# A change to a kernel

A Trainium2 kernel in raw Bass. Each change is traced through the code before it is run; then its result is given, and at the end why.

## The inputs

From the reference program:

~~~python
D_MODEL = 1024
BATCH = 1
SEQ = 256
DEPTH = 1
CHUNK = 64
D_CONV = 512
CONV_WIDTH = 31
N_HEADS = 8
HEAD_DIM = 64
D_ATTN = N_HEADS * HEAD_DIM
D_MIX = D_CONV + D_ATTN
Q_BLOCK = 128
D_FF = 2816
EPS = 1e-6
N_IN = 2 * D_CONV + 3 * D_ATTN + N_HEADS
DEPTH_2 = 2
PLE_DIM = 256
N_A_LAYERS = DEPTH_2 // 2
N_B_LAYERS = DEPTH_2 - N_A_LAYERS
GDN_HEADS = 8
GDN_HEAD_DIM = 128
GDN_WIDTH = GDN_HEADS * GDN_HEAD_DIM
CONV_WIDTH_2 = 4
GDN_CHUNK = 64
SB_HEADS = 8
SB_HEAD_DIM = 128
SB_WIDTH = SB_HEADS * SB_HEAD_DIM
SB_BLOCK = 128
FFN_HIDDEN = -(-8 * D_MODEL // (3 * 256)) * 256
_drawn_inputs = setup_inputs
def setup_inputs(seed=0):
    out = dict(first_inputs(seed))
    for name, value in second_inputs(seed + 1).items():
        if name != "x":
            out[name + "_2"] = value
    return out
def setup_inputs(seed=0):
    import zlib
    import numpy as np
    out = dict(_drawn_inputs(seed))
    spreads = {}
    factors = {'conv_ln_b': 4.036,
     'ffn2_norm': 3.006,
     'ln_mix_2': 3.091,
     'ln_ffn_2': 3.456,
     'ln_ple_2': 8.0,
     'gdn_norm_2': 5.851,
     'kv_norm_2': 5.529,
     'k_norm_2': 8.0,
     'sb_q_norm_2': 8.0}
    for name, (base, spread) in spreads.items():
        noise = np.random.default_rng([zlib.crc32(name.encode()), seed]).standard_normal(out[name].shape)
        drawn = base * np.exp(spread * noise) if base else spread * noise
        out[name] = __import__('jax').numpy.asarray(drawn.astype(out[name].dtype))
    for name, factor in factors.items():
        out[name] = (out[name] * factor).astype(out[name].dtype)
    return out
~~~

## The kernel

This version passes the check below. Parts that the changes do not touch are left out, as marked.

~~~python
from contextlib import ExitStack
import math
import concourse.bass as bass
from concourse import mybir
F32 = mybir.dt.float32
F32R = mybir.dt.float32r
I32 = mybir.dt.int32
ALU = mybir.AluOpType
ACT = mybir.ActivationFunctionType
AX_X = mybir.AxisListType.X
P = 128
EPS = 1e-6
BIG = 1e30
SIGN = -(1 << 31)
def build_program(nc, a, out):
# ... lines 16 to 26 left out
    H2 = a["gdn_a_log_2"].shape[1]
    HG = H2 // 4
    W4 = a["gdn_conv_2"].shape[1]
    PAD4 = W4 - 1
    QKV = 3 * H2
    PLE = a["p_2"].shape[3]
    RAW, SPLIT = 4, 4
    WARM = 11
    PE_TAPS = 7
    EARLY = 8
    SLOT = 4 * 512
    slots, first = [], {}
    BESIDE = NBLK - 2
    def stream_gate_up(name, w, ple=None):
        first[name] = len(slots)
        v = w.rearrange("(k p) (g n) -> p k g n", p=P, g=2)
        for j in range(NBLK):
            if ple is not None and j == BESIDE:
                stream_wide(f"ple_p{ple}", a["ple_w_proj_2"][ple])
            for h in range(2):
                slots.append([(("k", k), v[:, 4 * h + k, :, j * 256:(j + 1) * 256]) for k in range(4)])
    def stream_blocks(name, w, blocks):
        first[name] = len(slots)
        v = w.rearrange("(k p) n -> p k n", p=P)
        for c in blocks:
            for h in range(2):
                slots.append([(("rows", 4), v[:, 4 * h:4 * h + 4, c * 512:(c + 1) * 512])])
    def stream_pairs(name, w):
        first[name] = len(slots)
        v = w[:, 0:2 * DC].rearrange("(k p) (g n) -> p k g n", p=P, g=2)
        for m in range(2):
            for h in range(2):
                slots.append([(("k", k), v[:, 4 * h + k, :, m * 256:(m + 1) * 256]) for k in range(4)])
    def stream_wide(name, w, pairs=None):
        first[name] = len(slots)
# ... lines 62 to 68 stand in the diff
        for s in range(KF // 2):
            slots.append([(("rows", 2), v[:, 2 * s:2 * s + 2, :])])
            if s in SEVEN:
                slots.append([])
    stream_gate_up("up0", a["ffn1_w13"][0])
    stream_down("down0", a["ffn1_w2"][0])
    stream_pairs("mix", a["w_in"][0])
    stream_blocks("mix_qkv", a["w_in"][0], (2, 3, 4))
    MIX_PAIRS = (2, 3, 0, 1)
    stream_wide("mix_out", a["w_out"][0], MIX_PAIRS)
    stream_gate_up("up1", a["ffn2_w13"][0])
    stream_down("down1", a["ffn2_w2"][0])
    stream_blocks("gdn", a["gdn_w_in_2"][0], (6, 0, 1, 2, 3, 4, 5, 7))
    stream_wide("gdn_out", a["gdn_w_out_2"][0])
    stream_gate_up("up2", a["ffn_w_in_2"][0], 0)
    stream_down("down2", a["ffn_w_out_2"][0])
    stream_wide("ple_g0", a["ple_w_gate_2"][0])
    stream_blocks("kv", a["w_kv_2"], (0, 1))
    stream_blocks("sbq", a["sb_w_q_2"][0], (0, 1))
    stream_blocks("sbv", a["w_kv_2"], (2, 3))
    stream_wide("sb_out", a["sb_w_out_2"][0])
    stream_gate_up("up3", a["ffn_w_in_2"][1], 1)
    stream_down("down3", a["ffn_w_out_2"][1])
    stream_wide("ple_g1", a["ple_w_gate_2"][1])
    NSLOT = len(slots)
    def up_slot(f, j):
        return first[f"up{f}"] + 2 * j + (1 if f >= 2 and j >= BESIDE else 0)
    WIDE = ["down0", "mix_out", "down1", "gdn_out", "down2", "ple_g0", "sb_out", "down3", "ple_g1"]
    wide_slots = {n: KF // 2 + len(SEVEN) if n[:4] == "down" else KD // 2 for n in WIDE}
    pair_at = {s + sum(x < s for x in SEVEN): s for s in range(KF // 2)}
    seven_at = {s + sum(x < s for x in SEVEN): m for m, s in enumerate(SEVEN)}
    SEVEN_SLOTS = [first[f"down{f}"] + i for f in range(4) for i in sorted(seven_at)]
    COMBINED = [w + 1 for w in SEVEN_SLOTS]
    NORM = [a["ffn1_norm"][0], a["mix_norm"][0], a["ffn2_norm"][0], a["final_norm"], a["ln_mix_2"][0],
            a["ln_ffn_2"][0], a["ln_ple_2"][0], a["kv_norm_2"], a["ln_mix_2"][1], a["ln_ffn_2"][1],
# ... lines 104 to 110 left out
    with ExitStack() as ctx:
# ... lines 112 to 114 left out
        def sem(name):
            if name not in made:
                made[name] = ctx.enter_context(nc.semaphore(name))
            return made[name]
# ... lines 119 to 126 left out
        def once(name):
            engine, names = next((engine, names) for engine, names in ONCE.items() if name in names)
            return sem(engine), names.index(name) + 1
        bank = [ctx.enter_context(nc.psum_tensor(f"bank{i}", [P, 512], F32)) for i in range(8)]
        sb("front", [P, 96])
        raw = [sb(f"raw{i}", [P, SLOT]) for i in range(RAW)]
# ... lines 133 to 183 left out
        hThi, hTlo, hnat, hblk, hraw, h_all, h_sum, p_in, pThi, pTlo, pp, row_tap, row_tap4 = region(
            [("hThi", [P, NBLK, 4, P], F32R), ("hTlo", [P, NBLK, 4, P], F32R),
             ("hnat", [P, 2, NT, 256], F32), ("hblk", [P, 2, 4, P], F32), ("hraw", [P, 2, 4, P], F32),
             ("h_all", [P, 4, P], F32), ("h_sum", [P, 2, 4, P], F32)],
# ... lines 188 to 191 left out
        sum_hi, sum_lo = (x[:].rearrange("p (m a) (b c) -> p m (a b) c", a=2, c=P) for x in (xThi, xTlo))
# ... lines 193 to 257 left out
        raw_in = [sem(f"raw_in{i}") for i in range(RAW)]
        w_hi, w_half, w_lo, w_used = sem("w_hi"), sem("w_half"), sem("w_lo"), sem("w_used")
        def out_bank(t, h):
            return bank[(6, 7, 2, 3)[2 * t + h]]
        arrived, total = [], [0] * RAW
        for w, pieces in enumerate(slots):
            if w >= 2:
                total[w % RAW] += 16 * len(pieces)
            arrived.append(total[w % RAW])
        def ahead(follows):
            return {"up1": 3, "up2": 3, "up3": 3, "ple_g0": 4, "kv": 4, "ple_g1": 4}.get(follows, 2)
        FIRST, PIECES = 2, 4
        def split_done(w, piece=PIECES - 1):
            return PIECES * w + piece + 1 if w < FIRST else w + 1 + FIRST * (PIECES - 1)
        HALVED = sorted(first[x] + i for x in ("mix", "up1", "gdn", "up2", "ple_g0", "kv", "up3", "ple_g1")
                        for i in range(1, ahead(x)))
        def half_split(w):
            return (w_half, HALVED.index(w) + 1) if w in HALVED else (w_lo, split_done(w))
        def piece_in(w, k):
            return sem(f"first_in{PIECES * w + k}")
        def turn(name):
            return TURN.index(name)
# ... lines 280 to 302 left out
        def _(sp):
# ... lines 304 to 319 left out
            for w, pieces in enumerate(slots):
# ... lines 321 to 337 left out
                if w == RAW:
                    load_consts()
                if w == first["mix"] + 8:
                    sp.wait_ge(w_used, first["mix"])
                    for i, name in enumerate(("conv_ln_g", "conv_ln_b", "out_norm_conv")):
                        sp.dma_start(ln_row[:, i, :], a[name][0].partition_broadcast(P)).then_inc(sem("m_rows"), 16)
                if w - RAW in rows_out:
                    n = block_of(*rows_out[w - RAW])
# ... lines 346 to 349 left out
                if w - RAW in cols_in:
                    n = block_of(*cols_in[w - RAW])
# ... lines 352 to 357 left out
                if w >= RAW:
                    sp.wait_ge(w_lo, split_done(w - RAW))
                dst = raw[w % RAW]
                for (kind, k), src in pieces:
# ... lines 362 to 365 left out
                    sp.dma_start(view, src).then_inc(piece_in(w, k) if w < FIRST else raw_in[w % RAW], 16)
# ... lines 367 to 372 left out
        def wait_wide(eng, m, t, b):
# ... lines 374 to 377 left out
            else:
                eng.wait_ge(w_used, first[WIDE[m]] + wide_slots[WIDE[m]])
        @block.scalar
        def _(act):
            split_to = [FIRST]
            steps = [0]
            def step(ins):
                steps[0] += 1
                ins.then_inc(sem("act_step"), 1)
                act.wait_ge(sem("act_step"), steps[0])
            def split(n):
                while split_to[0] < min(n, NSLOT):
                    w = split_to[0]
                    act.wait_ge(raw_in[w % RAW], arrived[w])
                    if w in COMBINED:
                        act.wait_ge(sem("seven_w"), COMBINED.index(w) + 1)
                    if w >= SPLIT:
                        act.wait_ge(w_used, w - SPLIT + 1)
                    c = slice(512 if w in SEVEN_SLOTS else 0, SLOT)
                    act.activation(whi[w % SPLIT][:, c], raw[w % RAW][:, c], ACT.Copy).then_inc(w_hi, 1)
# ... lines 398 to 442 left out
            def ffn(f):
# ... lines 444 to 447 left out
                                   ACT.Copy).then_inc(sem("ffn_hi"), 1)
                for j in range(NBLK):
                    s = up_slot(f, j)
                    beside = f >= 2 and j == BESIDE
                    if f >= 2 and j == BESIDE - 2:
                        act.wait_ge(sem("p_T"), f - 1)
                        act.activation(pThi[:].rearrange("p k t -> p (k t)"), bank[6][:], ACT.Copy).then_inc(sem("p_hi"), 1)
                    if beside:
                        e = first[f"ple_p{f - 2}"]
                        split(e + SPLIT)
                        for t in range(NT):
                            act.wait_ge(*((sem("pp_mm0"), f - 1) if t == 0 else (w_used, e + 1)))
                            for h in range(2):
                                ins = act.activation(pp[:, t, h * 512:(h + 1) * 512], bank[6 + h][:], ACT.Copy)
                            ins.then_inc(sem("pp_in"), 1)
                            if t == 0:
                                hidden_hi(j - 2)
                    split(s + (0 if j == 0 else 1) + SPLIT)
                    for t in range(NT):
                        if t == 0:
                            act.wait_ge(sem("ffn_mm0"), NBLK * f + j + 1)
                        else:
                            split(s + 1 + SPLIT)
                            act.wait_ge(w_used, s + 2)
                        if f or j >= 2:
                            act.wait_ge(sem("ffn_blk"), NBLK * f + j - 1)
                        act.activation(hnat[:, j % 2, t, :], bank[2 * (j % 2) + t][:, 0:256],
                                       ACT.Silu).then_inc(sem("ffn_silu"), 1)
                    split(s + 2 + SPLIT)
                    if j >= 2 and not beside:
                        hidden_hi(j - 2)
                    if f == 0 and j == 4:
                        act.wait_ge(sem("consts_in"), 16 * N_LOADS)
                        act.activation(narrow_m[:, :, 0, :], narrow[:, :, 0:H1], ACT.Copy)
# ... lines 482 to 497 stand in the diff
                act.wait_ge(w_used, s + 2)
                for t in range(NT):
                    ins = act.activation(a_nat[:, t, :], bank[t][:], ACT.Copy)
                ins.then_inc(did("m_a"), 1)
                act.wait_ge(*once("m_flx"))
                act.activation(flT[:], bank[6][0:2 * H1, 0:SEQ], ACT.Copy).then_inc(did("m_flT"), 1)
                act.preload_act_table(ACT.Sigmoid)
                def gate(m):
                    return act.activation(gs[:, 2 * m:2 * m + 2, :].rearrange("p c t -> p (c t)"), bank[1 + 2 * m][:], ACT.Sigmoid)
                act.wait_ge(*once("m_aT"))
                gate(0).then_inc(did("m_sig0"), 1)
                split(s + 2 + SPLIT)
                split(s + 3 + SPLIT)
                act.wait_ge(w_used, s + 4)
                gate(1).then_inc(did("m_sig1"), 1)
                split(s + 4 + SPLIT)
                act.wait_ge(*once("m_z"))
                step(act.activation(zfe[:], zfe[:], ACT.Exp))
                act.activation(zfe[:], zfe[:], ACT.Ln, bias=1.0).then_inc(did("m_ln"), 1)
                split(s + 6 + SPLIT)
                act.wait_ge(*once("m_minus"))
                for i in range(2):
                    for r in range(2):
                        rows = slice(r * D1, (r + 1) * D1)
                        ins = act.activation(qz[rows, 4 * i + r:4 * i + r + 3:2, :],
                                             bank[4 + i][rows, :].rearrange("p (c t) -> p c t", c=2), ACT.Copy, scale=D1 ** -0.5)
                ins.then_inc(did("m_q"), 1)
                act.wait_ge(*once("m_cum"))
                z6 = bank[6][:, 288:288 + NT * H1].rearrange("p (t j r) -> p t j r", t=NT, r=2)
                act.activation(cumx[:, :, :, 0], z6[:, :, :, 1], ACT.Copy)
                act.activation(cumx[:, :, :, D1], z6[:, :, :, 0], ACT.Copy).then_inc(did("m_cum_in"), 1)
                split(s + 7 + SPLIT)
                act.activation(ident_r[:], ident[:], ACT.Copy)
                act.activation(mask_r[:], mask1[:], ACT.Copy)
# ... lines 532 to 547 left out
                act.wait_ge(w_used, s + 10)
# ... lines 549 to 599 left out
            def mixer2():
                s = first["gdn"]
                split(s + 1 + SPLIT)
                act.wait_ge(w_used, s + 2)
# ... lines 604 to 624 left out
                for b in range(6):
# ... lines 626 to 640 left out
                    act.wait_ge(w_used, s + 2 * b + 2)
# ... lines 642 to 661 left out
                    if b == 5:
                        decay(UNITS)
                        decay(UNITS + 1)
                        act.wait_ge(w_used, s + 14)
# ... lines 666 to 722 left out
            def embed(i, m_before, n):
                norm(n, m_before, f"ple_g{i}")
                m = WIDE.index(f"ple_g{i}")
# ... lines 726 to 731 left out
            def mixer3(gate):
# ... lines 733 to 770 left out
                norm(7, WIDE.index("ple_g0"), "kv", before=gate)
                split(s + 1 + SPLIT)
                turn_hi("n8", 0, xThi2)
                act.wait_ge(w_used, s + 2)
# ... lines 775 to 779 left out
                act.wait_ge(w_used, s + 4)
# ... lines 781 to 783 left out
                act.wait_ge(w_used, s + 6)
# ... lines 785 to 790 left out
                act.wait_ge(w_used, s + 8)
# ... lines 792 to 799 left out
                act.wait_ge(w_used, s + 10)
# ... lines 801 to 808 left out
                act.wait_ge(w_used, s + 12)
# ... lines 810 to 817 left out
            def piece_hi(w, k):
                c = slice(k * 512, (k + 1) * 512)
                act.wait_ge(piece_in(w, k), 16)
                act.activation(whi[w][:, c], raw[w][:, c], ACT.Copy).then_inc(w_hi, 1)
# ... lines 822 to 860 left out
        def _(pool):
            steps = [0]
            def step(ins):
                steps[0] += 1
                ins.then_inc(sem("pool_step"), 1)
                pool.wait_ge(sem("pool_step"), steps[0])
# ... lines 867 to 905 left out
            def mixer1():
                norm(1)
                pool.wait_ge(w_used, first["mix"])
# ... lines 909 to 926 left out
            def mixer2():
# ... lines 928 to 936 left out
                pool.wait_ge(w_used, first["gdn"])
# ... lines 938 to 941 left out
                all_ones = ones[64:, :].unsqueeze(1).broadcast_to([64, 4, P])
                step(pool.tensor_tensor(rows_of[64:], all_ones, all_ones, ALU.subtract))
                pool.memset(u4[:, :, 0:PAD4], 0.0).then_inc(did("g_zero"), 1)
                pool.memset(maskT[:], 0.0)
                pool.memset(same8[:], 1.0)
                pool.memset(S[0:NU], 0.0)
                step(pool.memset(lvl[:], 1.0))
                for c in range(8):
                    pool.memset(inv8[:, c, :, c:c + 1], 1.0)
                v = same8[:].rearrange("p (i j) -> p i j", j=8)
                step(select(v, ALU.is_ge, 0.0, 0, [[-8, 16], [0, 8]], 1))
                select(v, ALU.is_ge, 0.0, 7, [[8, 16], [0, 8]], -1)
                select(maskT[:], ALU.is_ge, -BIG, 0, [[1, P]], -1)
                views = [lvl[:, l - 3, :].rearrange("p (i j) -> p i j", j=2 ** l) for l in range(3, 6)]
                for i, v in enumerate(views):
                    b = 2 ** (i + 3)
                    ins = select(v, ALU.is_ge, 0.0, -b, [[-2 * b, 64 // b], [0, b]], 1)
                step(ins)
                for i, v in enumerate(views):
                    b = 2 ** (i + 3)
                    ins = select(v, ALU.is_ge, 0.0, 2 * b - 1, [[2 * b, 64 // b], [0, b]], -1)
                ins.then_inc(did("g_masks"), 1)
                pool.wait_ge(*once("g_zero"))
                for t in range(NT):
                    root(ors[:, t, :], oms[:, t, :], oss[:, t, :], P, ("g_oss", "g_ors"), t + 1)
            def mixer3():
                norm(7)
                pool.wait_ge(w_used, first["kv"])
                pool.memset(masks[:, BANNED:NOTHING + 1], 0.0)
                step(pool.memset(masks[:, NEG_TRI:NEG_ONE + 1], -1.0))
                select(masks[:, BANNED], ALU.is_ge, -BIG, -1, [[1, P]], -1)
                select(masks[:, NEG_TRI], ALU.is_ge, 0.0, 0, [[-1, P]], 1).then_inc(did("s_masks"), 1)
                for i in range(2):
                    for b in range(2):
# ... lines 976 to 984 stand in the diff
                    step(pool.tensor_tensor(h_all[:], hThi[:, s].bitcast(F32), hTlo[:, s].bitcast(F32), ALU.add))
                    if n >= 2:
                        pool.wait_ge(sem("seven_lo"), n - 1)
                    v = h_sum[:, m % 2]
                    pool.tensor_tensor(v[:, S3], h_all[:, 2], h_all[:, 0], ALU.subtract)
# ... lines 990 to 995 stand in the diff
            norm(2)
            hidden_sums(1)
            mixer2()
            norm(5)
            hidden_sums(2)
            norm(6)
            mixer3()
            norm(9)
            hidden_sums(3)
            norm(10)
        @block.vector
        def _(dve):
            split_to = [FIRST]
            steps = [0]
            def step(ins):
                steps[0] += 1
# ... lines 1012 to 1022 stand in the diff
                while split_to[0] < min(n, NSLOT):
                    w = split_to[0]
                    if w in SEVEN_SLOTS:
                        combine(w)
                    dve.wait_ge(w_hi, split_done(w))
                    if w in HALVED:
                        c = slice(0, SLOT // 2)
                        dve.tensor_tensor(wlo[w % SPLIT][:, c], raw[w % RAW][:, c], whi[w % SPLIT][:, c].bitcast(F32),
                                          ALU.subtract).then_inc(w_half, 1)
                    c = slice(SLOT // 2 if w in HALVED else 512 if w in SEVEN_SLOTS else 0, SLOT)
                    dve.tensor_tensor(wlo[w % SPLIT][:, c], raw[w % RAW][:, c], whi[w % SPLIT][:, c].bitcast(F32),
                                      ALU.subtract).then_inc(w_lo, 1)
                    split_to[0] += 1
            def norm_scale(n, t):
                if n == 8:
                    dve.wait_ge(sem("turn_T"), 4 * turn("n7") + 2 * t + 2)
                else:
                    dve.wait_ge(sem("norm_rstd"), nth(n, t))
                c = 2 * (7 if n == 8 else n) + t
                dve.wait_ge(sem(f"gain_in{n % 2}"), 16 * (n // 2 + 1))
                if n == FINAL + 1:
                    dve.wait_ge(sem("final_x"), t + 1)
                for b in range(2):
                    part = slice(b * 512, (b + 1) * 512)
                    dve.scalar_tensor_tensor(out=xs[:, t, part], in0=X[:, t, part], scalar=rstd[:, c:c + 1], in1=gain[n % 2][:, part],
                                             op0=ALU.mult, op1=ALU.mult).then_inc(sem("turn_in"), 1)
            def turn_lo(name, t, hi=None, lo=None):
                hi, lo = hi or xThi, lo or xTlo
                for b in range(2):
                    dve.wait_ge(sem("turn_hi"), 4 * turn(name) + 2 * t + b + 1)
                    part = (slice(None), slice(4 * b, 4 * b + 4), slice(t * P, (t + 1) * P))
                    dve.tensor_tensor(lo[part], bank[4 + b][:].rearrange("p (k c) -> p k c", k=4),
                                      hi[part].bitcast(F32), ALU.subtract).then_inc(sem("turn_lo"), 1)
            def norm(n, follows, hi=None, lo=None, before=None):
# ... lines 1057 to 1067 left out
            def residual(name, scale):
                m = WIDE.index(name)
# ... lines 1070 to 1079 left out
            def shared_sums(done, scale):
# ... lines 1081 to 1086 left out
                dve.wait_ge(w_used, done)
# ... lines 1088 to 1090 left out
                into(bank[1], (1, 1), (1, 0))
            def ffn(f):
                def hidden_lo(j):
                    n = block_of(f, j)
                    dve.wait_ge(sem("ffn_hi"), n + 1)
                    dve.tensor_tensor(hidden_tiles(hTlo, j), hraw[:, n % 2].rearrange("p b (m q) -> p m b q", m=4),
                                      hidden_tiles(hThi, j).bitcast(F32), ALU.subtract).then_inc(sem("ffn_lo"), 1)
                def hidden_blocks(j):
                    n = block_of(f, j)
                    dve.wait_ge(sem("ffn_h"), 2 * n + 2)
                    if n >= 2:
                        dve.wait_ge(*wrote(n - 2))
                    dve.transpose(hblk[:, n % 2].rearrange("p i (m q) -> p m i q", m=4),
                                  hnat[:, j % 2].rearrange("p t (k i q) -> p (t k) i q", k=2, i=4)).then_inc(sem("ffn_blk"), 1)
                for j in range(NBLK):
                    s = up_slot(f, j)
                    if f >= 2 and j == BESIDE - 2:
                        dve.wait_ge(sem("p_hi"), f - 1)
                        dve.tensor_tensor(pTlo[:].rearrange("p k t -> p (k t)"), bank[6][:],
                                          pThi[:].rearrange("p k t -> p (k t)").bitcast(F32), ALU.subtract).then_inc(sem("p_lo"), 1)
                    if f >= 2 and j == BESIDE:
                        split(first[f"ple_p{f - 2}"] + SPLIT)
                        hidden_lo(j - 2)
                    split(s + (0 if j == 0 else 1) + SPLIT)
                    for t in range(NT):
                        if t:
                            split(s + 1 + SPLIT)
                        dve.wait_ge(sem("ffn_silu"), 2 * (NBLK * f + j) + t + 1)
                        dve.tensor_tensor(hnat[:, j % 2, t, :], hnat[:, j % 2, t, :],
                                          bank[2 * (j % 2) + t][:, 256:512], ALU.mult).then_inc(sem("ffn_h"), 1)
                    split(s + 2 + SPLIT)
                    hidden_blocks(j)
                    if j >= 2 and not (f >= 2 and j == BESIDE):
                        hidden_lo(j - 2)
                    if f == 0 and j == 4:
# ... lines 1126 to 1140 stand in the diff
                dve.tensor_copy(tap4[:].rearrange("p k c -> p (k c)"), bank[7][:, P:P + W4 * QKV]).then_inc(did("m_tap"), 1)
                dve.wait_ge(*once("narrow_hi"))
                dve.tensor_tensor(narrow_m[:, :, 1, :], narrow[:, :, 0:H1], narrow_m[:, :, 0, :].bitcast(F32), ALU.subtract)
                dve.tensor_tensor(narrow_g[:, :, 1, :], narrow[:, :, H1:], narrow_g[:, :, 0, :].bitcast(F32), ALU.subtract)\
                   .then_inc(did("narrow_lo"), 1)
            def mixer1():
                s = first["mix"]
                taps = [0, 0]
                def convolve_pair(m, n):
                    until = min(taps[m] + n, TAPS - PE_TAPS)
                    for k in range(taps[m], until):
                        for i in range(2):
                            c = 2 * m + i
                            src = u[:, c, k:k + SEQ]
                            if k == 0:
                                ins = dve.tensor_scalar(y[:, c, :], src, tap[:, k, c:c + 1], chan[:, c:c + 1], ALU.mult, ALU.add)
                            else:
                                dve.wait_ge(sem(f"c_conv{m}"), 2 * (k - 1) + i + 1)
                                ins = dve.scalar_tensor_tensor(out=y[:, c, :], in0=src, scalar=tap[:, k, c:c + 1],
                                                               in1=y[:, c, :], op0=ALU.mult, op1=ALU.add)
                            ins.then_inc(sem(f"c_conv{m}"), 1)
                    taps[m] = until
                def convolve_next():
                    convolve_pair(0 if taps[0] <= taps[1] else 1, 1)
                def convolve(n):
                    for i in range(2 * n):
                        convolve_next()
                def gated_pair(m):
                    dve.tensor_tensor(u[:, 2 * m:2 * m + 2, PAD:], bank[2 * m][:].rearrange("p (c t) -> p c t", c=2),
                                      gs[:, 2 * m:2 * m + 2, :], ALU.mult).then_inc(did(f"m_u{m}"), 1)
                    dve.wait_ge(*once(f"m_u{m}"))
                split(s + 1 + SPLIT)
                dve.wait_ge(*once("m_zero_u"))
                dve.tensor_tensor(diag[:], tap[:, TAPS - PE_TAPS:TAPS, :].rearrange("p k c -> p (k c)").unsqueeze(2)
                                  .broadcast_to([P, CT * PE_TAPS, 32]),
                                  eye32[:, 0:32].unsqueeze(1).broadcast_to([P, CT * PE_TAPS, 32]), ALU.mult).then_inc(did("m_diag"), 1)
# ... lines 1177 to 1189 left out
                step(dve.tensor_tensor(zf[:], bank[6][:, SEQ:SEQ + NT * H1].rearrange("p (t h) -> p t h", t=NT),
                                       forget_b[:].unsqueeze(1).broadcast_to([P, NT, H1]), ALU.add))
# ... lines 1192 to 1195 left out
                dve.scalar_tensor_tensor(out=lf[:], in0=zf[:], scalar=0.0, in1=zfe[:], op0=ALU.min, op1=ALU.subtract)\
# ... lines 1197 to 1210 left out
                for t in range(NT):
                    dve.tensor_tensor(yA[:, t, :].rearrange("p (h c) -> p h c", h=H1),
                                      bank[2 + t][:].rearrange("p (h c) -> p h c", h=H1),
                                      rinv[:, t, :].unsqueeze(2).broadcast_to([P, H1, D1]), ALU.mult).then_inc(sem("a_y"), 1)
# ... lines 1215 to 1220 left out
                for t in range(NT):
                    dve.wait_ge(sem("a_hi"), t + 1)
                    dve.tensor_tensor(xTlo[:, CT:KD, t * P:(t + 1) * P], bank[2 + t][:].rearrange("p (k c) -> p k c", k=4),
                                      xThi[:, CT:KD, t * P:(t + 1) * P].bitcast(F32), ALU.subtract).then_inc(sem("a_lo"), 1)
# ... lines 1225 to 1241 left out
                for t in range(NT):
                    dve.wait_ge(sem("c_hi"), t + 1)
                    dve.tensor_tensor(xTlo[:, 0:CT, t * P:(t + 1) * P], bank[t][:].rearrange("p (k c) -> p k c", k=4),
                                      xThi[:, 0:CT, t * P:(t + 1) * P].bitcast(F32), ALU.subtract).then_inc(sem("c_lo"), 1)
            def by_head(v, t, g):
                return vec[:, v, t, 4 * g:4 * g + 4].unsqueeze(2).broadcast_to([P, 4, P])
            def mixer2():
                s = first["gdn"]
                def log_decay():
                    dve.wait_ge(*once("g_ab"))
                    z7 = bank[7][:, SEQ:SEQ + 4 * H2].rearrange("p (t h) -> p t h", t=NT)
                    dve.tensor_tensor(zab[:, :, 0:H2], z7[:, :, 0:H2], dt_bias[:].unsqueeze(1).broadcast_to([P, NT, H2]), ALU.add)
# ... lines 1254 to 1257 left out
                    dve.scalar_tensor_tensor(out=gl[:, :, H2:], in0=zab[:, :, H2:], scalar=0.0, in1=eab[:, :, H2:],
                                             op0=ALU.min, op1=ALU.subtract)
                    step(dve.scalar_tensor_tensor(out=gl[:, :, 0:H2], in0=zab[:, :, 0:H2], scalar=0.0, in1=eab[:, :, 0:H2],
                                                  op0=ALU.max, op1=ALU.add))
                    dve.scalar_tensor_tensor(out=gl[:, :, 0:H2], in0=gl[:, :, 0:H2], scalar=-1.0,
                                             in1=a_log[:].unsqueeze(1).broadcast_to([P, NT, H2]), op0=ALU.mult, op1=ALU.mult)\
                       .then_inc(did("g_g"), 1)
                def decay_rows():
# ... lines 1266 to 1269 left out
                    step(dve.tensor_tensor(rows_in[:, 1].bitcast(F32R), turned_rows, rows_in[:, 0], ALU.subtract))
                    for i in range(2):
                        ins = dve.tensor_tensor(rows_of[32 * i:32 * i + 32], rows_in[:, i:i + 1, :].broadcast_to([32, 4, P]),
                                                of_head.unsqueeze(2).broadcast_to([32, 4, P]), ALU.mult)
                    ins.then_inc(did("g_rows"), 1)
                def gate_gain(b):
                    for t in range(NT):
                        v = sg[:, t, b * 512:(b + 1) * 512].rearrange("p (h c) -> p h c", h=4)
                        dve.tensor_tensor(v, v, head_gain[:, GDNG:GDNG + 1, :].broadcast_to([P, 4, P]), ALU.mult)\
# ... lines 1279 to 1286 left out
                def near_diagonal(i):
# ... lines 1288 to 1290 left out
                    for r in range(0, P, 32):
                        rows = slice(r, r + 32)
                        ins = dve.tensor_tensor(v[rows], A_near[i][rows, :, rows],
                                                same8[rows, rows].unsqueeze(1).broadcast_to([32, n, 32]), ALU.mult)
# ... lines 1295 to 1297 left out
                def eliminate(j):
                    if j == 0:
                        dve.wait_ge(sem("i_nearT"), 1)
                    for half, (i0, i1) in enumerate(((j + 1, 4), (max(j + 1, 4), 8))):
                        if i0 < i1:
                            lower8 = bank[2 + half][0:NU, :].rearrange("p (i b j) -> p b i j", i=4, b=16)
                            shape = [NU, j + 1, 16, i1 - i0]
                            ins = dve.tensor_tensor(prod8[:, 0:j + 1, :, i0:i1],
                                                    lower8[:, :, i0 - 4 * half:i1 - 4 * half, j].unsqueeze(1).broadcast_to(shape),
                                                    inv8[:, 0:j + 1, :, j:j + 1].broadcast_to(shape), ALU.mult)
                    step(ins)
                    ins = dve.tensor_tensor(inv8[:, 0:j + 1, :, j + 1:], inv8[:, 0:j + 1, :, j + 1:], prod8[:, 0:j + 1, :, j + 1:],
                                            ALU.subtract)
# ... lines 1311 to 1314 left out
                def first_T(q):
# ... lines 1316 to 1319 left out
                    dve.tensor_tensor(T[q].rearrange("p h (b c) -> p h b c", b=16), v.unsqueeze(2).broadcast_to(shape),
                                      same8[:].rearrange("p (b c) -> p b c", b=16).unsqueeze(1).broadcast_to(shape), ALU.mult)\
# ... lines 1322 to 1332 left out
                for b in range(6):
                    split(s + 2 * b + 1 + SPLIT)
                    if b == 5:
# ... lines 1336 to 1342 left out
                        step(dve.tensor_tensor(vec[:, COL], lk, vec[:, G_], ALU.subtract))
# ... lines 1344 to 1379 left out
                dve.wait_ge(w_used, s + 14)
# ... lines 1381 to 1383 left out
                for l in range(3, 6):
                    b, n = 2 ** l, UNITS * (l - 3)
                    for q in range(UNITS):
# ... lines 1387 to 1389 left out
                        dve.tensor_tensor(Y[q].rearrange("p (h i j) -> p h i j", h=4, j=b),
                                          bank[q][:].rearrange("p (h i j) -> p h i j", h=4, j=2 * b)[:, :, :, 0:b],
                                          lvl[:, l - 3, :].rearrange("p (i j) -> p i j", j=b).unsqueeze(1).broadcast_to([P, 4, 64 // b, b]),
                                          ALU.mult).then_inc(sem("i_Y_in"), 1)
                    for q in range(UNITS + 1):
                        if q < UNITS:
                            v = T[q].rearrange("p h (i j) -> p (h i) j", j=2 * b)[:, :, 0:b]
                            dve.wait_ge(sem("i_Z"), n + q + 1)
                            dve.tensor_tensor(v, v, bank[q][:, 0:256].rearrange("p (n j) -> p n j", j=b), ALU.subtract)\
# ... lines 1399 to 1409 left out
                for q in range(UNITS):
                    dve.wait_ge(sem("i_Z"), UNITS * 3 + q + 1)
                    dve.tensor_tensor(U[q][0:64, :, 64:], U[q][0:64, :, 64:], bank[q][0:64, 0:256].rearrange("p (h c) -> p h c", h=4),
                                      ALU.subtract)\
# ... lines 1414 to 1420 left out
                for g in range(HG):
                    dve.wait_ge(sem("r_kS"), g + 1)
                    step(dve.tensor_tensor(TQ[g][:], bank[6 + g][:].rearrange("p (h c) -> p h c", h=4), by_head(CKS, 1, g), ALU.mult))
                    dve.tensor_tensor(R2[g][:], bv[:, 1, g * 512:(g + 1) * 512].rearrange("p (h c) -> p h c", h=4), TQ[g][:],
                                      ALU.subtract).then_inc(sem("r_r"), 1)
# ... lines 1426 to 1463 left out
            def head_norm(i, b):
                for t in range(NT):
# ... lines 1466 to 1472 left out
                    ins = dve.tensor_tensor(w, v, krs[:, i, t, 4 * b:4 * b + 4].unsqueeze(2).broadcast_to([P, 4, P]), ALU.mult)
                    if i:
                        step(ins)
                        ins = dve.tensor_tensor(w, w, head_gain[:, QG:QG + 1, :].broadcast_to([P, 4, P]), ALU.mult)
                    ins.then_inc(sem("s_rows"), 1)
            def mixer3(add):
# ... lines 1479 to 1493 left out
                def softplus_lo(u):
                    dve.wait_ge(sem("sb_sp_hi"), u + 1)
                    dve.tensor_tensor(sp_lo[u], sab[:, u], sp_hi[u].bitcast(F32), ALU.subtract).then_inc(sem("sb_sp_lo"), 1)
                def out_lo(pair):
                    part = (slice(None), slice(2 * pair, 2 * pair + 2), slice(None))
                    dve.wait_ge(sem("sb_hi"), pair + 1)
                    dve.tensor_tensor(xTlo[part], bank[SB_OUT[pair]][:].rearrange("p (k c) -> p k c", k=2), xThi[part].bitcast(F32),
                                      ALU.subtract).then_inc(sem("sb_lo"), 1)
# ... lines 1502 to 1537 left out
            def piece_lo(w, k):
                c = slice(k * 512, (k + 1) * 512)
                dve.wait_ge(w_hi, split_done(w, k))
                dve.tensor_tensor(wlo[w][:, c], raw[w][:, c], whi[w][:, c].bitcast(F32), ALU.subtract).then_inc(w_lo, 1)
# ... lines 1542 to 1547 left out
            def first_lo(t, b):
                part = (slice(None), slice(4 * b, 4 * b + 4), slice(t * P, (t + 1) * P))
                dve.wait_ge(sem("turn_hi"), 2 * t + b + 1)
                dve.tensor_tensor(xTlo[part], bank[4 + b][:].rearrange("p (k c) -> p k c", k=4), xThi[part].bitcast(F32),
                                  ALU.subtract).then_inc(sem("turn_lo"), 1)
# ... lines 1553 to 1600 left out
        def _(pe):
# ... lines 1602 to 1607 left out
                return x[:, k // 2, 2 * t + k % 2, :] if x is hThi or x is hTlo else x[:, k, t * P:(t + 1) * P]
            def ring(w):
                return whi[w % SPLIT], wlo[w % SPLIT]
            def rows(w, t, src, k0, nk, psums, begins, ends, only=None, by_bank=None, between=None):
                order = [(k, c) for k in only or range(nk) for c in range(len(psums))]
                if by_bank:
                    order.sort(key=lambda x: x[1])
                for n, (k, c) in enumerate(order):
                    if between and n == nk:
                        between()
                    if t == 0 and k == nk // 2 and w in HALVED:
                        pe.wait_ge(w_lo, split_done(w))
                    at = (k * len(psums) + c) * 512
                    ins = passes(psums[c][:], [tile(x, k0 + k, t) for x in src],
                                 [x[:, at:at + 512] for x in ring(w)], begins and k == 0, ends and k == nk - 1)
                    if by_bank and n == nk - 1:
                        ins.then_inc(by_bank, 1)
                return ins
            def turn_T(name, t, halves=range(2)):
                for b in halves:
                    pe.wait_ge(sem("turn_in"), turned_in(name, t, b))
                    before = 4 * turn(name) + 2 * t + b - 1
                    if before > 0:
                        pe.wait_ge(sem("turn_lo"), before)
                    for k in range(4):
                        ins = pe.transpose(bank[4 + b][:, k * P:(k + 1) * P],
                                           xs[:, t, (4 * b + k) * P:(4 * b + k + 1) * P], ident[:])
                    ins.then_inc(sem("turn_T"), 1)
            def turned(name, t, b=1):
                pe.wait_ge(sem("turn_lo"), 4 * turn(name) + 2 * t + b + 1)
            def seven(f, i):
                w, m, s = first[f"down{f}"] + i, seven_at[i], pair_at[i]
                begins = m == 0
                def product(psum, lhs, at, rhs, fresh):
                    return passes(psum[:], lhs, [x[:, 512 * rhs:512 * rhs + 512] for x in at], fresh, False)
# ... lines 1643 to 1649 stand in the diff
                    pe.wait_ge(sem("ffn_h"), 2 * (NBLK * f + NBLK - 1) + 2)
                product(bank[4], hidden(0, 0), ring(w), 1, begins)
                product(bank[7], hidden(0, 1), ring(w), 3, False)
                pe.wait_ge(sem("seven_lo"), len(SEVEN) * f + m + 1)
                product(bank[6], combined(S4), ring(w), 2, False).then_inc(w_used, 1)
                pe.wait_ge(w_lo, split_done(w + 1))
                product(bank[5], combined(S1), ring(w + 1), 0, begins)
                product(bank[1], combined(S3), ring(w + 1), 1, begins)
                product(bank[0], combined(S2), ring(w + 1), 2, begins)
                product(bank[3], hidden(1, 1), ring(w + 1), 3, False).then_inc(w_used, 1)
            def wide(name, src, ready=None, middle=None, pairs=None, order=None, k_ready=None, ready_t=None):
                s, n = first[name], wide_slots[name]
                order = order or [(i, t) for i in range(n - SPLIT) for t in range(NT)] + \
                    [(i, t) for t in range(NT) for i in range(n - SPLIT, n)]
                for i, t in order:
                    if src is hT and i not in pair_at:
                        continue
                    if src is hT and i in seven_at:
                        if t == 0:
                            seven(int(name[4:]), i)
                        continue
                    if t == 0:
                        pe.wait_ge(*half_split(s + i))
                        if ready:
                            ready(pair_at[i] if src is hT else i)
                    if ready_t:
                        ready_t(i, t)
                    if i == 0 and k_ready:
                        k_ready(t)
                    last = (i, t) == (n - 1, NT - 1)
                    if last and middle and not pairs:
                        middle()
                    k0 = 2 * (pairs[i] if pairs else pair_at[i] if src is hT else i)
                    ins = rows(s + i, t, src, k0, 2, [out_bank(t, 0), out_bank(t, 1)], i == 0, i == n - 1,
                               by_bank=sem("wide_half") if i == n - 1 else None, between=middle if last and pairs else None)
                    if t == NT - 1:
                        ins.then_inc(w_used, 1)
                    elif i == n - 1:
                        ins.then_inc(sem("wide_mm0"), 1)
            def block_rows(s, src, banks, k_ready=None, tilewise=False, done0=None, free=None, beside=None, inside=None):
# ... lines 1690 to 1693 left out
                for h, t in order:
# ... lines 1695 to 1711 left out
                    if t == NT - 1:
                        ins.then_inc(w_used, 1)
            def block_cols(s, src, banks, k_ready=None, halfway=None):
                tiles = [slice(0, SEQ)] if k_ready is None else [slice(t * P, (t + 1) * P) for t in range(NT)]
                for t, tok in enumerate(tiles):
                    for h in range(2):
                        if h == 0 and k_ready:
                            k_ready(t)
                        if t == 0:
                            pe.wait_ge(w_lo, split_done(s + h))
# ... lines 1722 to 1731 left out
                        if t == len(tiles) - 1:
                            ins.then_inc(w_used, 1)
# ... lines 1734 to 1750 left out
            def ffn(f):
                def first_blocks():
                    s, name = up_slot(f, 0), turn_of_up[f]
                    def part(i, t):
# ... lines 1755 to 1762 left out
                        if t:
                            ins.then_inc(w_used, 1)
# ... lines 1765 to 1803 left out
            def mixer1():
# ... lines 1805 to 1837 left out
                def scores(h):
# ... lines 1839 to 1846 left out
                    pe.matmul(diagonal, ident_r[:], mask_r[:].unsqueeze(1).broadcast_to([P, NT, P]), start=False, stop=True,
# ... lines 1848 to 1916 left out
            def mixer2():
# ... lines 1918 to 1956 left out
                def decay(n):
# ... lines 1958 to 1963 left out
                    pe.matmul(row[:].rearrange("p (h c) -> p h c", h=4), gident_r[:], gmask_r[:].unsqueeze(1).broadcast_to([P, 4, P]),
                              start=True, stop=False, skip_group_check=True)
                    pe.matmul(row[:].rearrange("p (h c) -> p h c", h=4), of_unit[:, n:n + 1].broadcast_to([P, P]),
# ... lines 1967 to 2086 left out
            def ple_product(i, t):
                s = first[f"ple_p{i}"]
                if t == 0:
                    pe.wait_ge(sem("p_lo"), i + 1)
                    pe.wait_ge(w_lo, split_done(s))
                else:
                    pe.wait_ge(sem("pp_in"), 2 * i + 1)
                rows(s, t, pT, 0, 2, [bank[6], bank[7]], True, True).then_inc(sem("pp_mm0") if t == 0 else w_used, 1)
            MIX_ORDER = [(0, 0), (0, 1), (1, 0), (1, 1), (2, 0), (3, 0), (2, 1), (3, 1)]
            def mixer3():
# ... lines 2097 to 2108 left out
                def banned(u):
                    z = bank[SB_BANK[u]][:].rearrange("p (h c) -> p h c", h=2 if u in SB_PAIR else 4)
                    mask = masks_r[:, BANNED:NOTHING + 1].rearrange("p m c -> p (m c)") if u in SB_PAIR else masks_r[:, BANNED]
                    pe.matmul(z, masks_r[:, SAME], mask.unsqueeze(1).broadcast_to(z.shape), start=True, stop=False, skip_group_check=True)
# ... lines 2113 to 2141 left out
                def output(p):
                    u0, u1, o = SB_PAIR[p], SB_QUAD[p // 2], bank[SB_OUT[p]]
                    pe.wait_ge(sem("sb_w"), max(SB_ENDS.index(u0), SB_ENDS.index(u1)) + 1)
# ... lines 2145 to 2150 left out
                def part(i, t):
# ... lines 2152 to 2156 left out
                    if t:
                        ins.then_inc(w_used, 1)
# ... lines 2159 to 2215 left out
            def first_block():
                for t in range(NT):
                    for h in range(2):
                        pe.wait_ge(sem("turn_lo"), 2 * t + h + 1)
                        for k in range(4):
                            if t == 0:
                                pe.wait_ge(w_lo, split_done(h, k))
# ... lines 2223 to 2228 left out
                        if t:
                            ins.then_inc(w_used, 1)
# ... lines 2231 to 2269 left out
~~~

## The check

Each version is built for the chip and then run in the instruction-level simulator with its race detector on. The run must end, and the outputs must be finite and agree with the reference within bounds. A version can fail by a data race, a semaphore race, a deadlock, NaN or inf, wrong values, a read of memory that it has not written, or a refusal by the build. The simulator fills memory that was never written with NaN and refuses most reads of bytes that still belong to an earlier tile.

## Change 1, to the kernel above

~~~diff
--- before.py
+++ after.py
@@ -62,7 +62,7 @@
         v = w.rearrange("(k p) n -> p k n", p=P)
         for s in pairs or range(w.shape[0] // (2 * P)):
             slots.append([(("rows", 2), v[:, 2 * s:2 * s + 2, :])])
-    SEVEN = (2, 3, 5, 6)
+    SEVEN = (1, 2, 4, 5, 6)
     def stream_down(name, w):
         first[name] = len(slots)
         v = w.rearrange("(k p) n -> p k n", p=P)
@@ -482,16 +482,20 @@
                         act.activation(narrow_g[:, :, 0, :], narrow[:, :, H1:], ACT.Copy).then_inc(did("narrow_hi"), 1)
                 def sums_hi(m):
                     act.wait_ge(sem("seven_sum"), len(SEVEN) * f + m + 1)
-                    act.activation(sum_hi[:, m], h_sum[:, m % 2], ACT.Copy).then_inc(sem("seven_hi"), 1)
+                    if m >= 4:
+                        act.wait_ge(w_used, SEVEN_SLOTS[len(SEVEN) * f + m - 4] + 2)
+                    act.activation(sum_hi[:, m % 4], h_sum[:, m % 2], ACT.Copy).then_inc(sem("seven_hi"), 1)
                 act.wait_ge(w_used, first[f"down{f}"])
                 sums_hi(0)
                 sums_hi(1)
                 split(first[f"down{f}"] + SPLIT + 2)
                 hidden_hi(NBLK - 2)
-                for m in range(2, len(SEVEN)):
-                    sums_hi(m)
+                sums_hi(2)
+                sums_hi(3)
                 split(first[f"down{f}"] + SPLIT + 4)
                 hidden_hi(NBLK - 1)
+                for m in range(4, len(SEVEN)):
+                    sums_hi(m)
             def mixer1():
                 s = first["mix"]
                 split(s + 1 + SPLIT)
@@ -976,9 +980,20 @@
                         for t in range(NT):
                             h = slice(4 * b, 4 * b + 4)
                             root(krs[:, i, t, h], kms[:, i, t, h], kss[:, i, t, h], P, ("s_kss", "s_krs"), 4 * i + 2 * b + t + 1)
+            def first_combined(n):
+                w = SEVEN_SLOTS[n]
+                pool.wait_ge(raw_in[w % RAW], arrived[w])
+                pool.wait_ge(w_lo, split_done(w + 1 - RAW))
+                b = raw[w % RAW][:].rearrange("p (q c) -> p q c", q=4)
+                t = raw[(w + 1) % RAW][:].rearrange("p (q c) -> p q c", q=4)
+                pool.tensor_tensor(t[:, 0:2], b[:, 0:1].broadcast_to([P, 2, 512]), b[:, 1:3], ALU.subtract).then_inc(sem("seven_t"), 1)
             def hidden_sums(f):
                 for m, s in enumerate(SEVEN):
                     n = len(SEVEN) * f + m
+                    if m == 2:
+                        first_combined(n - 2)
+                    if m >= 2:
+                        first_combined(n - 1)
                     pool.wait_ge(sem("ffn_lo"), NBLK * f + s + 1)
                     if n:
                         pool.wait_ge(sem("seven_sum"), n)
@@ -990,6 +1005,7 @@
                     step(pool.tensor_tensor(v[:, S1], h_all[:, 2], h_all[:, 3], ALU.add))
                     step(pool.tensor_tensor(v[:, S2], v[:, S1], h_all[:, 0], ALU.subtract))
                     pool.tensor_tensor(v[:, S4], h_all[:, 1], v[:, S2], ALU.subtract).then_inc(sem("seven_sum"), 1)
+                first_combined(len(SEVEN) * f + len(SEVEN) - 1)
             norm(0)
             hidden_sums(0)
             mixer1()
@@ -1012,11 +1028,9 @@
                 ins.then_inc(sem("dve_step"), 1)
                 dve.wait_ge(sem("dve_step"), steps[0])
             def combine(w):
-                dve.wait_ge(raw_in[w % RAW], arrived[w])
-                dve.wait_ge(w_lo, split_done(w + 1 - RAW))
+                dve.wait_ge(sem("seven_t"), SEVEN_SLOTS.index(w) + 1)
                 b = raw[w % RAW][:].rearrange("p (q c) -> p q c", q=4)
                 t = raw[(w + 1) % RAW][:].rearrange("p (q c) -> p q c", q=4)
-                step(dve.tensor_tensor(t[:, 0:2], b[:, 0:1].broadcast_to([P, 2, 512]), b[:, 1:3], ALU.subtract))
                 step(dve.tensor_tensor(t[:, 2], b[:, 2], t[:, 0], ALU.subtract))
                 dve.tensor_tensor(t[:, 3], b[:, 3], t[:, 2], ALU.subtract).then_inc(sem("seven_w"), 1)
             def split(n):
@@ -1126,15 +1140,17 @@
                         setup()
                 def sums_lo(m):
                     dve.wait_ge(sem("seven_hi"), len(SEVEN) * f + m + 1)
-                    dve.tensor_tensor(sum_lo[:, m], h_sum[:, m % 2], sum_hi[:, m].bitcast(F32), ALU.subtract).then_inc(sem("seven_lo"), 1)
+                    dve.tensor_tensor(sum_lo[:, m % 4], h_sum[:, m % 2], sum_hi[:, m % 4].bitcast(F32), ALU.subtract).then_inc(sem("seven_lo"), 1)
                 sums_lo(0)
                 sums_lo(1)
                 split(first[f"down{f}"] + SPLIT + 2)
                 hidden_lo(NBLK - 2)
-                for m in range(2, len(SEVEN)):
-                    sums_lo(m)
+                sums_lo(2)
+                sums_lo(3)
                 split(first[f"down{f}"] + SPLIT + 4)
                 hidden_lo(NBLK - 1)
+                for m in range(4, len(SEVEN)):
+                    sums_lo(m)
             def setup():
                 dve.wait_ge(*once("setup_T"))
                 dve.tensor_copy(tap[:].rearrange("p k c -> p (k c)"), bank[7][:, 0:P])
@@ -1643,7 +1659,7 @@
                 def hidden(t, k):
                     return [x[:, s, 2 * t + k, :] for x in hT]
                 def combined(q):
-                    return [x[:, m, q, :] for x in (sum_hi, sum_lo)]
+                    return [x[:, m % 4, q, :] for x in (sum_hi, sum_lo)]
                 pe.wait_ge(w_lo, split_done(w))
                 pe.wait_ge(sem("ffn_lo"), NBLK * f + s + 1)
                 if begins:
~~~

### Trace

1. Hunks in diff order.
   - `SEVEN` becomes (1, 2, 4, 5, 6), with five members.
   - ACT `sums_hi` uses `sum_hi[:, m % 4]` with a new `w_used` wait for m >= 4, and sum 4 moves after `hidden_hi(NBLK - 1)`.
   - Pool gains `first_combined(n)`, which writes quarters 0 and 1 of `raw[(w + 1) % RAW]` and increments the new `seven_t`.
   - `hidden_sums` calls it at m = 2, at m >= 2 and after the loop.
   - DVE `combine` loses its two waits and its first subtract, and waits on `seven_t`.
   - DVE `sums_lo` mirrors ACT. PE `combined` indexes `m % 4`.

2. Layout. KF = 22, so there are 11 pairs and 16 slots per down stream. `pair_at` is 0,1,3,5,6,8,10,12,13,14,15 for pairs 0..10. `seven_at` is {1:0, 3:1, 6:2, 8:3, 10:4}, and the combined slots are 2,4,7,9,11. No combined slot is also a seven slot. In `wide`, n - SPLIT = 12, so the last combined slot (11) stays in the part ordered by slot, and the four tail slots are plain pairs. Slot 0 still comes first and opens banks 6,7,2,3, so the False flags for 7, 6 and 3 in `seven` hold. m = 0 opens 4, 5, 1 and 0 at slot 1, under the `ffn_h` wait that covers banks 0 and 1.

3. Does `sum_hi` hold five sums? The view of xThi is `(m a)` with a = 2 over 8 rows, so four. m = 4 reuses index 0. ACT waits for `SEVEN_SLOTS[5f] + 2` = down + 3, the count after the third `w_used` increment of this stream, on slot down + 2, where S2 is the last product that reads combined sums. The DVE write follows `seven_hi`. The PE read of m = 4 waits for `seven_lo` 5f + 5. The overwrite is ordered.

4. h_sum has two halves, indexed by m % 2. With five per ffn, n = 4 and n = 5 both use half 0, while the pool waits only for `seven_lo` >= 4 at n = 5. Can the pool overwrite n = 4 early? The pool first waits for `ffn_lo` >= 11 + 2. The PE waited for `seven_lo` 5 before the m = 4 products, the down stream then finished, and only later can DVE produce block 1 of ffn 1. The ACT read precedes `seven_hi`, which DVE waited on. The order is real, though no longer direct. At n = 6 the last user of half 1 is n = 3, and the wait is for 5. Within a stream, n = 4 waits for 3, which covers n = 2.

5. `first_combined` hazards. For w, the pool waits for `raw_in` `arrived[w]`, so the source has landed in full. Can a later load fill that count? Slot w + 4 waits for `w_lo` `split_done(w)`, which DVE reaches only after `combine(w)` and so after `seven_t`. No. The destination held slot w - 3, and `w_lo` `split_done(w - 3)` follows both DVE's read and ACT's through `w_hi`. For n = 2, w - 3 = down + 3 is itself a seven slot whose raw was read by the pool and by `combine`. The pool's read precedes `seven_t` 2, which precedes that `w_lo`.

6. `combine` after the edit. Quarter 0 comes from the pool under `seven_t`. Quarter 2 is stepped before quarter 3 reads it, and `seven_w` goes up last. ACT waits for `seven_w` before the combined slot, and all four quarters are ordered before it. The two removed DVE waits are now held by the pool and reach DVE through `seven_t`. The reload at w + 5 waits for `split_done(w + 1)`. The new op has fp32 SBUF operands shaped [P,2,512], one a stride-0 broadcast. GpSimd may read SBUF, and no PSUM is involved.

7. Deadlock, first trips. At j = 9 DVE runs `split(s + 2 + SPLIT)` to down + 2, so it handles slot down + 1 and needs `seven_t` 5f + 1. The pool reaches n = 0 after sums 0 and 1, which need blocks 1 and 2 plus `seven_lo` of the previous ffn. It then needs slot down + 1 loaded (`w_lo` of down - 3) and `w_lo` of down - 2, both earlier in DVE's order. At j = 10 DVE reaches down + 3. The pool makes n = 1 straight after n = 0, before the block 4 wait, and needs `w_lo` of down. No cycle.

8. Middle trips. DVE takes sums 0 and 1, then splits down + 4 and down + 5. ACT's down + 5 needs `w_used` down + 2, thus seven 0 with `seven_lo` 5f + 1, already given. Sum 2 needs block 4 and `seven_lo` 5f + 1. Before sum 3 the pool runs n = 2 on slot down + 6: its load needs `w_lo` of down + 2 and its target `w_lo` of down + 3, both done. Then DVE takes sums 2 and 3 and splits down + 6 and down + 7, with `seven_t` 5f + 3 present. ACT's slot down + 7 needs `w_used` down + 4, that is seven 1 through its first slot, and `seven_lo` 5f + 2 is present.

9. Last trips. Before sum 4 the pool runs n = 3 on down + 8: it needs `w_lo` of down + 4 for the load and down + 5 for the target, both done. Sum 4 needs `seven_lo` 5f + 3. ACT then waits for `w_used` down + 3, which split down + 6 already required. n = 4, on down + 10, needs `w_lo` of down + 6 and down + 7, given by split to down + 8. Later splits find `seven_t` 5f + 4 and 5f + 5. The pool enters its next `norm` only afterwards, and nothing it waits on there is used here.

10. SP also carries the hidden-block copies between weight loads, keyed by `rows_out` and `cols_in`, whose construction is left out. Slot down + 3 was empty and is now a real load needed before `hidden_blocks(10)`. Blocks in mid-stream already need real slots up to s + 5 before `hidden_blocks(j)`, and down + 3 is exactly s + 5 for j = 10. The same spacing serves. The body of `shared_sums` and its `done` are not fully printed. The last combined slot was 10 with n - SPLIT = 11 and is now 11 with 12, so either natural formula still fits.

11. Weighing. The sub-block products are the same seven on five pairs instead of four, with the same hi/lo splitting, so rounding changes little. One extra semaphore is added. The riskiest new access is the pool's write into `raw[(w + 1) % RAW]`, closed by `pool.wait_ge(w_lo, split_done(w + 1 - RAW))`. Next is the reuse of sum index 0, closed by the added `w_used` wait. The forecast is a pass, with the remaining doubt in the unprinted SP schedule.

Verdict before the run: it passes the check (chance of passing: 84 in 100).

### Result

The version passed the check. It also gave the right result on a Trainium2 chip.

## Why change 1 passed

A near version deadlocked:

~~~text
DeadlockException: Deadlock detected!
simulate(): machine quiescent with 42 timeline(s) still parked — deadlock:
  core 0 I-1363: parked on SemWait { wait: SyncWait { sync_type: semaphore, id: 141, ant_name: Some("seven_w"), wait_mode: sem_ge_imm, wait_value: Some(2), wait_reg: None }, receive_overhead_ns: 4 }
  core 0 I-273: parked on SemWait { wait: SyncWait { sync_type: semaphore, id: 106, ant_name: Some("w_lo"), wait_mode: sem_ge_imm, wait_value: Some(32), wait_reg: None }, receive_overhead_ns: 0 }
[cut]
~~~

From that version to this one:

~~~diff
--- before.py
+++ after.py
@@ -991,6 +991,8 @@
                 for m, s in enumerate(SEVEN):
                     n = len(SEVEN) * f + m
+                    if m == 2:
+                        first_combined(n - 2)
                     if m >= 2:
-                        first_combined(n - 2)
+                        first_combined(n - 1)
                     pool.wait_ge(sem("ffn_lo"), NBLK * f + s + 1)
                     if n:
@@ -1004,6 +1006,5 @@
                     step(pool.tensor_tensor(v[:, S2], v[:, S1], h_all[:, 0], ALU.subtract))
                     pool.tensor_tensor(v[:, S4], h_all[:, 1], v[:, S2], ALU.subtract).then_inc(sem("seven_sum"), 1)
-                for m in range(len(SEVEN) - 2, len(SEVEN)):
-                    first_combined(len(SEVEN) * f + m)
+                first_combined(len(SEVEN) * f + len(SEVEN) - 1)
             norm(0)
             hidden_sums(0)
~~~

The easiest place to break is the pool's order of work around down-slot 3. In the last up block (j = 10), DVE runs `split(s + 2 + SPLIT)`, which includes that slot. Its `combine` waits for `seven_t` 2, so the pool's second `first_combined` must come first. DVE gives `seven_lo` 1 only later, in `sums_lo(0)`.

In this version the pool runs `first_combined(n - 2)` and `first_combined(n - 1)` at m == 2, both before `pool.wait_ge(sem("seven_lo"), n - 1)` of sum 2. They need only earlier splits, so the cycle is absent.

The near version ran `first_combined(n - 2)` alone there. The second call came at m = 3, behind sum 2 and its wait for `seven_lo` 1. DVE waited for the pool and the pool for DVE.

The message fits at f = 0. down0 begins at slot 22, so down-slot 3 is slot 25, and `split_done(25)` = 25 + 1 + 6 = 32, the parked `w_lo` value. The parked `seven_w` 2 is the wait that ACT makes before slot 26, the second combined slot. The message names no engines; likely these are that ACT wait and a waiter on slot 25's split, such as SP's wait at slot 29. The rule, that a wait cannot pass if its increment sits behind it in a cycle, follows from the code and the message.

The trace in hindsight. Step 7 decided it: "The pool makes n = 1 straight after n = 0, before the block 4 wait", with DVE reaching down + 3 at j = 10. Step 8 adds that sum 2 needs `seven_lo` 5f + 1, which is the other half of the near version's cycle. The slot maps, `w_used` counts and `h_sum` waits recount as written.



Step 10 rested on left-out SP lines and on the unprinted `done` of `shared_sums`. The pass settles both for the simulator, and the chip's right result agrees.

To carry over. When part of a weight's preparation moves to another engine's queue, find where the consumer first needs each piece, and check that the producer issues it ahead of any wait which that consumer satisfies only later.
